# A change to a kernel

A Trainium2 kernel in raw Bass. Each change is traced through the code before it is run; then its result is given, and at the end why.

## The inputs

From the reference program:

~~~python
D_MODEL = 1024
BATCH = 1
SEQ = 256
DEPTH = 2
N_A_LAYERS = DEPTH // 2
N_B_LAYERS = DEPTH - N_A_LAYERS
MLSTM_HEADS = 4
MLSTM_INNER = 2 * D_MODEL
MLSTM_HEAD_DIM = MLSTM_INNER // MLSTM_HEADS
CONV_WIDTH = 4
MLSTM_CHUNK = 128
ATTN_HEADS = 16
ATTN_HEAD_DIM = D_MODEL // ATTN_HEADS
MOBA_BLOCK = 256
MOBA_TOPK = 3
MOBA_QCHUNK = 32
N_EXPERTS = 16
N_GROUPS = 4
EXPERTS_PER_GROUP = N_EXPERTS // N_GROUPS
MOE_TOPK = 2
D_FF_EXPERT = 512
MOE_ROW_BLOCK = 256
DEEPNORM_ALPHA = (2.0 * DEPTH) ** 0.25
DEEPNORM_BETA = (8.0 * DEPTH) ** -0.25
LN_EPS = 1e-5
N_MOD_PER_LAYER = 6
DEPTH_2 = 4
CHUNK = 64
N_MIXERS = 3
EPS = 1e-6
POOL_WINDOWS = (2, 4, 8, 16)
N_POOL_GROUPS = len(POOL_WINDOWS)
POOL_GROUP = D_MODEL // N_POOL_GROUPS
SB_HEAD_DIM = 64
SB_HEADS = D_MODEL // SB_HEAD_DIM
Q_BLOCK = 128
S5_GROUP = 16
S5_GROUPS = D_MODEL // S5_GROUP
S5_STATE = 64
S5_DT_MIN = 1e-3
S5_DT_MAX = 1e-1
MEM_LEN = 256
XA_HEADS = 4
XA_HEAD_DIM = D_MODEL // XA_HEADS
CONV_WIDTH_2 = 3
def setup_inputs(seed=0):
    out = dict(first_inputs(seed))
    for name, value in second_inputs(seed + 1).items():
        if name != "x":
            out[name + "_2"] = value
    return out
def setup_inputs(seed=0):
    import zlib
    import numpy as np
    out = dict(_drawn_inputs(seed))
    spreads = {}
    factors = {'a_gn_g': 8.0,
     'a_skip': 8.0,
     'pool_scale_2': 2.833,
     's5_a_re_2': 64.0,
     's5_a_im_2': 38.192,
     's5_log_dt_2': 38.888,
     's5_b_re_2': 53.048,
     's5_b_im_2': 53.584,
     's5_c_re_2': 54.856,
     's5_c_im_2': 53.768,
     'xa_norm_g_2': 8.0,
     'mem_norm_g_2': 8.0,
     'ffn_conv_b_2': 5.161,
     'final_norm_g_2': 7.629}
    for name, (base, spread) in spreads.items():
        noise = np.random.default_rng([zlib.crc32(name.encode()), seed]).standard_normal(out[name].shape)
        drawn = base * np.exp(spread * noise) if base else spread * noise
        out[name] = __import__('jax').numpy.asarray(drawn.astype(out[name].dtype))
    for name, factor in factors.items():
        out[name] = (out[name] * factor).astype(out[name].dtype)
    return out
~~~

## The kernel

This version passes the check below. Parts that the changes do not touch are left out, as marked.

~~~python
from contextlib import ExitStack
import numpy as np
import concourse.bass as bass
from concourse import mybir
F32 = mybir.dt.float32
F32R = mybir.dt.float32r
ALU = mybir.AluOpType
ACT = mybir.ActivationFunctionType
AX = mybir.AxisListType
P = 128
T = 256
TT = T // P
D = 1024
KD = D // P
# ... lines 15 to 18 left out
MH = 4
MI = 2 * D
MD = MI // MH
NM = MI // P
AH = 16
AD = D // AH
NE = 16
# ... lines 26 to 31 stand in the diff
SP = 64
SC = D // SG
NT5 = SG // 2
G5 = 4
NS5 = 32
XH = 4
XD = D // XH
# ... lines 39 to 41 left out
NSPLIT = 3
NARENA = 17000
SLOT = 2048
NB = 4
# ... lines 46 to 53 left out
NCOLS = 0
for _name, _n in COLS:
# ... lines 56 to 62 stand in the diff
    CONST_AT[_name] = NCONST
    NCONST += _n
ADA_REST = [(v, h) for v in (3, 4, 5, 6, 7, 12, 13, 8, 9, 10, 11) for h in range(4)]
def constants():
    out = np.zeros((P, NCONST), np.float32)
    i, j = np.arange(P)[:, None], np.arange(T)[None, :]
    def put(name, v):
        out[:, CONST_AT[name]:CONST_AT[name] + v.shape[1]] = v
# ... lines 71 to 77 left out
    put("past0", np.where(i < j, 1.0, 0.0))
    put("past1", np.where(i < j[:, :P], 1.0, 0.0))
    cnt = np.stack([1.0 / np.minimum(np.arange(1, T + 1), w) for w in WINDOWS]).reshape(1, -1)
# ... lines 81 to 86 stand in the diff
        self.sem, self.old, self.new, self.n = sem, old, new, 0
    def up(self, *name):
        self.n += 1
        if name:
            self.new[name] = self.n
        return 1
    def named(self, *name):
        self.new[name] = self.n
    def at(self, *name):
        return 1 if self.old is None else self.old[name]
class Waits:
    def __init__(self, eng):
        self.eng, self.met = eng, {}
    def wait_ge(self, sem, value):
        if value > 0 and self.met.get(id(sem), 0) < value:
            self.met[id(sem)] = value
            self.eng.wait_ge(sem, value)
class Book:
    def __init__(self):
        self.counts, self.units, self.unit_at, self.bank = {}, [], {}, {}
class Split:
    def __init__(self, hi, lo):
        self.hi, self.lo = hi, lo
    def __getitem__(self, key):
        return Split(self.hi[key], self.lo[key])
class Views:
    pass
def cols_of(w, c0, n):
    return w[:, c0:c0 + n].rearrange("(k p) n -> p k n", p=P)
def rows_of(w, k0, nk):
    return w[k0 * P:(k0 + nk) * P, :].rearrange("(k p) n -> p k n", p=P)
def row(v):
    return v.rearrange("(a n) -> a n", a=1).broadcast_to([P, v.shape[0]])
def build(nc, A, out, old):
    new = Book()
    ctx = ExitStack()
    with ctx:
        def sb(name, shape):
            return ctx.enter_context(nc.sbuf_tensor(name, shape, F32))
        def sem(name):
            return ctx.enter_context(nc.semaphore(name))
        def count(name):
            return Count(sem(name), None if old is None else old.counts[name], new.counts.setdefault(name, {}))
        ring = [sb(f"ring{i}", [P, SLOT]) for i in range(NSLOT)]
        parts, parts32 = [], []
        for i in range(NSPLIT):
            with nc.sbuf_tensor(f"parts{i}", [P, 2, SLOT], F32R) as part:
# ... lines 134 to 141 left out
        MOD = sb("MOD", [P, 112])
        WR = sb("WR", [P, KD, NE])
        BR = sb("BR", [P, NE])
# ... lines 145 to 150 stand in the diff
        ARENA = sb("ARENA", [P, NARENA])
        RT = sb("RT", [P, D])
        GATE = SHARED[:, :].rearrange("p (g n) -> p g n", g=4)
        MEMN = SHARED[:, 0:2048].rearrange("p (k t) -> p k t", k=KD)
        banks = [ctx.enter_context(nc.psum_tensor(f"bank{i}", [P, 512], F32)) for i in range(8)]
        sums = count("sums_done")
# ... lines 157 to 159 left out
        hi = count("high_parts_done")
        lo = count("low_parts_done")
# ... lines 162 to 168 left out
        def bank2(b):
            return banks[b][:, :].rearrange("p (a t) -> p a t", a=2)
        def const(name, n=None):
            a = CONST_AT[name]
            return CONST[:, a:a + (n or dict(CONSTS)[name])]
# ... lines 174 to 176 left out
        ident = const("ident")
        def bank_of(*key):
            return 4 if old is None else old.bank[key]
        units = [] if old is None else old.units
# ... lines 181 to 185 left out
        for layer in range(DEPTH2):
# ... lines 187 to 195 left out
        class Arena:
# ... lines 197 to 210 left out
            def take2(self, *shape, at=None):
                n = int(np.prod(shape))
                return Split(self.take(*shape, at=at, whole=ARENA_R),
                             self.take(*shape, at=None if at is None else at + n, whole=ARENA_R))
        def mlstm_tiles():
# ... lines 216 to 222 left out
            v.E, v.S, v.ST = a.take(3 * P), a.take(3 * P), a.take(3 * P)
            v.m, v.bn = a.take(16), a.take(TT * 6)
# ... lines 225 to 239 stand in the diff
            v.HT, v.KVH = a.take2(KD, T), a.take2(KD, T)
            v.q, v.k, v.v = a.take(KD, T), a.take(KD, T), a.take(TT, D)
            v.o = a.take2(KD, T, at=2 * KD * T)
# ... lines 243 to 303 left out
        ML, MO, MB, PO = mlstm_tiles(), moe_tiles(), moba_tiles(), pool_tiles()
        ST, XA, FN, S5 = stick_tiles(), cross_tiles(), ffn_tiles(), s5_tiles()
        def powers_steps(C, S, w, n, top):
            while n < top:
                shape = [P, C.shape[1], n]
                cn, sn = (v[:, :, n - 1:n].broadcast_to(shape) for v in (C, S))
                low, high = slice(0, n), slice(n, 2 * n)
# ... lines 311 to 320 left out
            return (m // 2) % 2 == 0
        block = ctx.enter_context(nc.Block())
# ... lines 323 to 330 stand in the diff
                    if before["m"] is None:
                        sp.wait_ge(sums.sem, before["taken"])
                    elif before["m"] % 3 == 2:
                        sp.wait_ge(plo.sem, low_value(before["m"]))
                    else:
                        sp.wait_ge(lo.sem, low_value(before["m"]))
                dst = ring[n % NSLOT][:, 0:size].rearrange("p (k n) -> p k n", k=k)
                eng.dma_start(dst, src).then_inc(slot_landed[n % NSLOT], 16)
# ... lines 339 to 353 stand in the diff
                    pe.wait_ge(slot_landed[n % NSLOT], 16 * (n // NSLOT + 1))
                    return ring[n % NSLOT][:, 0:size].rearrange("p (k n) -> p k n", k=k)
                if m % 3 == 2:
                    pe.wait_ge(plo.sem, low_value(m))
                else:
                    pe.wait_ge(lo.sem, low_value(m))
                return Split(*(parts[m % NSPLIT][:, i, 0:size].rearrange("p (k n) -> p k n", k=k) for i in range(2)))
# ... lines 361 to 368 stand in the diff
            def next_bank(*key):
# ... lines 370 to 376 stand in the diff
                    eng.matmul(o, l.hi, r.lo, start=False, stop=False)
                    return eng.matmul(o, l.lo, r.hi, start=False, stop=stop)
                return eng.matmul(o, l, r, start=start, stop=stop)
            def transposes(b, pairs, *key):
                for at, src in pairs:
                    m, w = src.shape[0], src.shape[1]
                    last = eng.transpose(banks[b][0:w, at:at + m], src, ident[0:m, 0:m])
                last.then_inc(sums.sem, sums.up(*key))
            def to_channels(w, src, nk, n_out, counter, *key):
                for n in range(0, n_out, 2):
                    b = next_bank(*key, n)
                    for j in range(2):
                        for k in range(nk):
                            last = mm(bank2(b)[:, j, :], w[:, k, (n + j) * P:(n + j + 1) * P], src[:, k, :],
                                      k == 0, k == nk - 1)
                    last.then_inc(sums.sem, sums.up(*key, n))
                    frees(b, counter, *key, n)
                taken()
            def to_tokens(w, src, nk, first, end, k0, *key):
                for t in range(TT):
                    for h in range(2):
# ... lines 398 to 400 left out
                        for k in range(nk):
                            last = mm(banks[b][:, :], src[:, k0 + k, t * P:(t + 1) * P],
                                      w[:, k, h * 512:(h + 1) * 512], first and k == 0, end and k == nk - 1)
                        if end:
                            last.then_inc(sums.sem, sums.up(*key, b))
                        else:
                            last.then_inc(sums.sem, sums.up())
# ... lines 408 to 415 left out
            def ada_step(v, h):
# ... lines 417 to 422 left out
                last.then_inc(sums.sem, sums.up("ada", v, h))
                frees(b, vector, "ada", v, h)
                taken()
            def ada_more(n=1):
                for _ in range(n):
                    if ada_rest:
                        ada_step(*ada_rest.pop(0))
# ... lines 430 to 487 left out
            def mlstm():
# ... lines 489 to 505 left out
                last.then_inc(sums.sem, sums.up("gates"))
                frees(b, vector, "gates")
                pe.wait_ge(vector.sem, vector.at("gates"))
                pe.wait_ge(landed["ident"], 16)
# ... lines 510 to 521 left out
                for h in range(MH):
# ... lines 523 to 534 left out
                    last.then_inc(sums.sem, sums.up("qk", h))
# ... lines 536 to 538 left out
                    pe.wait_ge(vector.sem, vector.at("weights", h))
# ... lines 540 to 542 left out
                    pe.wait_ge(scalar.sem, scalar.at("turned", h))
# ... lines 544 to 546 left out
                    for t in range(TT):
                        b = next_bank("hh", h, t)
                        for k in range(t + 1):
                            blk = (0, 1)[t] if k == 0 else 2
                            last = mm(banks[b][:, :], ML.ST[:, blk * P:(blk + 1) * P],
                                      v[:, (0, 1)[t] if k == 0 else 0, :], k == 0, k == t)
                        last.then_inc(sums.sem, sums.up("hh", h, t))
# ... lines 554 to 564 left out
                for s in range(8):
                    w = take(("mlstm_out", s), rows_of(A["a_w_out"], 2 * s, 2), False)
                    to_tokens(w, ML.xc, 2, s == 0, s == 7, 2 * s, "mlstm_out")
# ... lines 568 to 575 stand in the diff
                b = next_bank(*key, "router")
                for t in range(TT):
                    for k in range(KD):
                        last = mm(banks[b][:, t * NE:(t + 1) * NE], MO.H[:, k, t * P:(t + 1) * P], WR[:, k, :],
# ... lines 580 to 615 stand in the diff
                ada_more(4)
                channels(X, vector, "moba")
# ... lines 618 to 640 left out
                def values(g):
# ... lines 642 to 645 left out
                    last.then_inc(sums.sem, sums.up("moba_o", g))
# ... lines 647 to 660 left out
            def early_keys(layer, which):
                pe.wait_ge(vector.sem, vector.at("memory_parts", layer))
# ... lines 663 to 665 left out
            def pool_mixer(layer):
# ... lines 667 to 672 left out
                for t in range(TT):
                    for g in range(4):
# ... lines 675 to 680 left out
                        if g % 2:
                            last.then_inc(sums.sem, sums.up("pool", layer, b))
# ... lines 683 to 809 left out
                    pe.wait_ge(vector.sem, vector.at("memory_parts", layer))
# ... lines 811 to 853 left out
                def up(s):
                    w = take(("ffn_g", layer, s), cols_of(w_up, FF + s * 256, 256))
                    to_channels(w, FN.HT, KD, 2, vector, "ffn_g", layer, s)
                    w = take(("ffn_u", layer, s), cols_of(w_up, s * 256, 256))
                    to_channels(w, FN.HT, KD, 2, vector, "ffn_u", layer, s)
                def down(s):
                    w = take(("ffn_d", layer, s), rows_of(w_dn, 2 * s, 2))
                    pe.wait_ge(vector.sem, vector.at("ffn_hid", layer, s))
                    to_tokens(w, FN.hids[(s // 2) % 3], 2, s == 0, s == KF // 2 - 1, 2 * (s % 2), "ffn_y", layer)
                    sums.named("ffn_down", layer, s)
# ... lines 864 to 887 left out
        def _(eng):
# ... lines 889 to 903 left out
            def low_part(n):
# ... lines 905 to 907 left out
                gp.wait_ge(hi.sem, m + 1)
                eng.tensor_tensor(p[:, 1, 0:size], w, p[:, 0, 0:size].bitcast(F32), ALU.subtract) \
                    .then_inc(plo.sem, 1)
            def ada_more(n=1):
                for _ in range(n):
                    if ada_rest:
                        low_ahead(("ada", *ada_rest.pop(0)))
# ... lines 915 to 943 left out
            def moe(layer):
                key = ("moe", layer)
                ada_more(4)
                load_norm(layer, 1, "ln%d" % (2 * layer), "done")
# ... lines 948 to 965 stand in the diff
            def values(*key, halves=range(2)):
                for s in halves:
# ... lines 968 to 989 left out
            def recurrence(layer):
# ... lines 991 to 998 left out
                def make_table(g):
                    gp.wait_ge(scalar.sem, scalar.at("s5_start", g))
                    C, S = S5.tables[g % 2]
# ... lines 1002 to 1061 left out
        def _(eng):
# ... lines 1063 to 1090 left out
                    sc.wait_ge(sums.sem, before["taken"])
                eng.copy(p[:, 0, 0:size], w).then_inc(hi.sem, 1)
            def order():
                sc.wait_ge(scalar.sem, scalar.n - lag[0])
            def act(o, i, f, *name, bias=0.0, scale=1.0, acc=None):
                order()
                eng.activation(o, i, f, bias=bias, scale=scale, accum_out=acc).then_inc(scalar.sem, scalar.up(*name))
            def copy(o, i, *name):
                order()
                eng.copy(o, i).then_inc(scalar.sem, scalar.up(*name))
# ... lines 1101 to 1103 left out
            def ada_more(n=1):
                for _ in range(n):
                    if ada_rest:
                        high_ahead(("ada", *ada_rest.pop(0)))
# ... lines 1108 to 1119 left out
            def split_high(dst, src, *name, scale=1.0):
                act(dst.hi, src, ACT.Identity, *name, scale=scale)
# ... lines 1122 to 1160 left out
            def mlstm():
# ... lines 1162 to 1175 left out
                for h in range(MH):
                    ada_more(3)
                    E = ML.E
# ... lines 1179 to 1187 left out
                    sc.wait_ge(sums.sem, sums.at("turned", h))
# ... lines 1189 to 1202 left out
                scalar.named("end", "mlstm")
            def moe(layer):
# ... lines 1205 to 1243 stand in the diff
                            for k in range(0, KD, 4):
# ... lines 1245 to 1256 stand in the diff
                fence("moe", 0)
                ada_more(4)
                for t in range(TT):
                    for k in range(0, KD, 4):
                        ks, cs = slice(k, k + 4), slice(t * P, (t + 1) * P)
                        sc.wait_ge(vector.sem, vector.at("moba", "modulated", t, k))
# ... lines 1263 to 1302 left out
            def memory_parts(layer):
                sc.wait_ge(scalar.sem, scalar.n)
                for k in range(KD):
                    split_high(XA.MG[:, k, :], MEMN[:, k, :], "memory_high", layer, k,
                               scale=col("mem_norm_g_2", 8 * layer + k))
# ... lines 1308 to 1362 left out
            def s5(layer):
# ... lines 1364 to 1380 left out
                def start_table(g):
# ... lines 1382 to 1385 left out
                    C, S = S5.tables[g % 2]
# ... lines 1387 to 1510 left out
        def _(eng):
# ... lines 1512 to 1534 left out
            def order():
                ve.wait_ge(vector.sem, vector.n - lag[0])
            def copy(o, i, *name):
                order()
                eng.tensor_copy(o, i).then_inc(vector.sem, vector.up(*name))
            def tt(o, a, b, op, *name):
                order()
                eng.tensor_tensor(o, a, b, op).then_inc(vector.sem, vector.up(*name))
            def ts(o, a, s1, s2, op0, op1, *name):
                order()
                if s2 is None:
                    eng.tensor_scalar(o, a, s1, None, op0).then_inc(vector.sem, vector.up(*name))
                else:
                    eng.tensor_scalar(o, a, s1, s2, op0, op1).then_inc(vector.sem, vector.up(*name))
# ... lines 1549 to 1555 left out
            def reduce(o, i, op, *name, negate=False):
                order()
                if negate:
                    eng.tensor_reduce(o, i, AX.X, op, negate=True).then_inc(vector.sem, vector.up(*name))
                else:
                    eng.tensor_reduce(o, i, AX.X, op).then_inc(vector.sem, vector.up(*name))
# ... lines 1562 to 1588 left out
            def ada_more(n=1):
                for _ in range(n):
                    if ada_rest:
                        ada_step(*ada_rest.pop(0))
            def split_low(dst, src, scale, *name):
                stt(dst.lo, src, scale, dst.hi.bitcast(F32), ALU.mult, ALU.subtract, *name)
# ... lines 1595 to 1678 left out
            def mlstm():
# ... lines 1680 to 1727 left out
                for h in range(MH):
                    ada_more(3)
                    bg, bs = bank_of("gate_rows", h), bank_of("qk", h)
                    E, S = ML.E, ML.S
# ... lines 1732 to 1782 left out
            def moe(layer):
                key = ("moe", layer)
                v = 6 * layer + 3
                fence(*(("mlstm",) if layer == 0 else ("moba",)))
# ... lines 1787 to 1801 stand in the diff
                ve.wait_ge(sums.sem, sums.at(*key, "router"))
                reduce(c2[:, 0:2], L, ALU.max)
                tt(pr, L, wide(c2[:, 0:2]), ALU.subtract, *key, "router")
                vector.named(*key, "logits")
                ve.wait_ge(scalar.sem, scalar.at(*key, "exp"))
# ... lines 1807 to 1826 left out
                ts(w1g, gmw, NEG, -NEG, ALU.mult, ALU.add)
                tt(sel, sel, w1, ALU.add)
# ... lines 1829 to 1869 stand in the diff
            def moba():
                fence("moe", 0)
                ada_more(4)
                for t in range(TT):
                    for k in range(0, KD, 4):
                        ks, cs = slice(k, k + 4), slice(t * P, (t + 1) * P)
                        ve.wait_ge(sums.sem, sums.at("moba", t, k))
                        modulated(t, k, 7, 6, MB.tmp, "moba")("moba", "modulated", t, k)
                        ve.wait_ge(scalar.sem, scalar.at("moba", "high", t, k))
# ... lines 1879 to 2007 left out
            def s5(layer):
# ... lines 2009 to 2067 left out
                V, PR = S5.V, S5.PR
# ... lines 2069 to 2252 left out
    _, names = program(None)
    nc, _ = program(names)
    r = run_bass_kernel_spmd(nc, [arrays], core_ids=[0])
    return r.results[0]["out_0"].reshape(1, T, D)
~~~

## The check

Each version is built for the chip and then run in the instruction-level simulator with its race detector on. The run must end, and the outputs must be finite and agree with the reference within bounds. A version can fail by a data race, a semaphore race, a deadlock, NaN or inf, wrong values, a read of memory that it has not written, or a refusal by the build. The simulator fills memory that was never written with NaN and refuses most reads of bytes that still belong to an earlier tile.

## Change 1, to the kernel above

~~~diff
--- before.py
+++ after.py
@@ -26,6 +26,7 @@
 NG = 4
 EG = NE // NG
 FE = 512
+NU = NE + 3
 DEPTH2 = 4
 WINDOWS = (2, 4, 8, 16)
 SG = 64
@@ -56,7 +57,8 @@
     COL_AT[_name] = NCOLS
     NCOLS += _n
 CONSTS = [("ident", 128), ("dist0", 128), ("dist1", 256), ("causal", 128), ("later", 128), ("negone", 128),
-          ("ones", 128), ("past0", 256), ("past1", 128), ("count", 4 * T), ("prio16", 16), ("prio4", 4)]
+          ("ones", 128), ("past0", 256), ("past1", 128), ("count", 4 * T), ("prio16", 16), ("prio4", 4),
+          ("place", 128), ("slot", 1)]
 CONST_AT = {}
 NCONST = 0
 for _name, _n in CONSTS:
@@ -81,6 +83,8 @@
     put("count", np.broadcast_to(cnt, (P, 4 * T)))
     put("prio16", np.broadcast_to(np.arange(16, 0, -1.0), (P, 16)))
     put("prio4", np.broadcast_to(np.arange(4, 0, -1.0), (P, 4)))
+    put("place", np.broadcast_to(np.arange(1, P + 1.0), (P, P)))
+    put("slot", i + 1.0)
     return out
 class Count:
     def __init__(self, sem, old, new):
@@ -145,6 +149,7 @@
         WIF = sb("WIF", [P, NM, 2 * MH])
         CSIL = sb("CSIL", [P, KD])
         STAT = sb("STAT", [P, 64])
+        BUSY = ctx.enter_context(nc.sbuf_tensor("BUSY", [P, 4], mybir.dt.int32))
         SCR = sb("SCR", [P, P])
         with nc.sbuf_tensor("ARENA_R", [P, NARENA], F32R) as ARENA_R:
             pass
@@ -225,15 +230,25 @@
             return v
         def moe_tiles():
             v, a = Views(), Arena()
-            v.H, v.HT = a.take(KD, T), a.take2(KD, T)
-            v.pr, v.sel, v.w1, v.w2, v.comb = (a.take(TT, NE) for _ in range(5))
+            x = a.take(3, 2 * KD * P, whole=ARENA_R)
+            v.XS = [Split(*(x[:, n, i * KD * P:(i + 1) * KD * P].rearrange("p (k s) -> p k s", k=KD)
+                            for i in range(2))) for n in range(3)]
+            v.XB = [x[:, n, :].rearrange("p (i k s) -> p i k s", i=2, k=KD) for n in range(3)]
+            v.mem = a.take(TT, D, at=2 * 2 * KD * P)
+            v.HR = a.take2(TT, D)
+            v.SIL = [a.take(FE) for _ in range(2)]
+            v.HID = a.take2(4, P)
+            v.H = a.take(KD, T, at=a.at)
+            v.Y = a.take2(D)
+            v.S = a.take(TT, 2 * P, whole=ARENA_R)
+            v.ST = [a.take(T, whole=ARENA_R) for _ in range(4)]
+            v.pr, v.sel, v.w1, v.w2 = (a.take(TT, NE) for _ in range(4))
+            v.place, v.comb = a.take(TT, NU), a.take(TT, NU)
+            v.weight = a.take(4)
             v.c2 = a.take(4)
             v.pairs, v.gs, v.gm = a.take(TT * NG, 6), a.take(TT, NG), a.take(TT, NG)
-            v.HID = [a.take2(4, T) for _ in range(2)]
-            v.CB = [a.take(T) for _ in range(2)]
-            v.SGT = [a.take(2, T) for _ in range(2)]
-            v.PR = [a.take(2, T) for _ in range(2)]
-            v.mem = a.take(TT, D)
+            v.load, v.top = a.take(NE), a.take(8)
+            v.most, v.pick, v.busy = a.take(3, NE), a.take(3, NE), a.take(4)
             return v
         def moba_tiles():
             v, a = Views(), Arena()
@@ -323,8 +338,15 @@
         @block.sync
         def _(eng):
             sp = Waits(eng)
+            busiest = {}
             for n, u in enumerate(units):
                 src = u["src"]
+                if u["spill"]:
+                    layer, o = u["spill"]
+                    if (layer, o) not in busiest:
+                        sp.wait_ge(vector.sem, vector.at("moe", layer, "busiest"))
+                        busiest[layer, o] = eng.value_load(BUSY[0:1, o:o + 1], min_val=0, max_val=NE - 1)
+                    src = u["pick"](busiest[layer, o])
                 k, size = src.shape[1], src.shape[1] * src.shape[2]
                 if n >= NSLOT:
                     before = units[n - NSLOT]
@@ -339,15 +361,15 @@
         @block.tensor
         def _(eng):
             pe = Waits(eng)
-            freed = [None] * 8
+            freed = [[] for _ in range(8)]
             turn = [0]
             split_count = [0]
             ada_rest = list(ADA_REST)
-            def take(key, src, split=True):
+            def take(key, src, split=True, spill=None, pick=None):
                 n = len(new.units)
                 m = split_count[0] if split else None
                 split_count[0] += split
-                new.units.append({"src": src, "m": m, "taken": 1})
+                new.units.append({"src": src, "m": m, "taken": 1, "spill": spill, "pick": pick})
                 new.unit_at[key] = n
                 k, size = src.shape[1], src.shape[1] * src.shape[2]
                 if not split:
@@ -361,8 +383,7 @@
             def taken():
                 new.units[-1]["taken"] = sums.n
             def bank(b, *key):
-                if freed[b]:
-                    counter, name = freed[b]
+                for counter, name in freed[b]:
                     pe.wait_ge(counter.sem, counter.at(*name))
                 new.bank[key] = b
                 return b
@@ -370,7 +391,7 @@
                 turn[0] = (turn[0] + 1) % 4
                 return bank(4 + turn[0], *key)
             def frees(b, counter, *name):
-                freed[b] = (counter, name)
+                freed[b] = [(counter, name)]
             def mm(o, l, r, start, stop):
                 if isinstance(l, Split):
                     eng.matmul(o, l.hi, r.hi, start=start, stop=False)
@@ -568,8 +589,8 @@
                 residual_banks("ln0")
                 sums.named("end", "mlstm")
             def moe(layer):
+                key = ("moe", layer)
                 ada_more(4)
-                key = ("moe", layer)
                 channels(X, vector, *key)
                 pe.wait_ge(landed["wr"], 16)
                 pe.wait_ge(vector.sem, vector.at(*key, "h"))
@@ -580,36 +601,127 @@
                                   k == 0, k == KD - 1)
                 last.then_inc(sums.sem, sums.up(*key, "router"))
                 frees(b, vector, *key, "router")
-                def up(e):
-                    for n in range(2):
-                        w = take((*key, "gate", e, n), cols_of(A["moe_w_gate"][layer, e], 256 * n, 256))
-                        to_channels(w, MO.HT, KD, 2, scalar, *key, "gate", e, n)
-                        if n == 0:
-                            pe.wait_ge(vector.sem, vector.at(*key, "comb"))
-                            b = next_bank(*key, "cb", e)
+                for t in range(TT):
+                    for k in range(0, KD, 4):
+                        b = next_bank(*key, "back", t, k)
+                        transposes(b, [(j * P, MO.H[:, k + j, t * P:(t + 1) * P]) for j in range(4)],
+                                   *key, "back", t, k)
+                        frees(b, vector, *key, "back", t, k)
+                before, ones = const("past0")[:, 0:P], const("ones")
+                pe.wait_ge(vector.sem, vector.at(*key, "mask"))
+                b = next_bank(*key, "places")
+                o = banks[b]
+                mm(o[:, 0:NE], before, MO.w1[:, 0, :], True, True)
+                mm(o[:, NE:2 * NE], ones, MO.w1[:, 0, :], True, False)
+                mm(o[:, NE:2 * NE], before, MO.w1[:, 1, :], False, True)
+                mm(o[:, 2 * NE:3 * NE], ones, MO.w1[:, 0, :], True, False)
+                mm(o[:, 2 * NE:3 * NE], ones, MO.w1[:, 1, :], False, True) \
+                    .then_inc(sums.sem, sums.up(*key, "places"))
+                frees(b, vector, *key, "load")
+                def gather(p, ks):
+                    n = min(2, NU - 2 * p) * P
+                    for k in ks:
+                        b = next_bank(*key, "in", p, k)
+                        pe.wait_ge(vector.sem, vector.at(*key, "one_hot", p))
+                        for i, part in enumerate((MO.HR.hi, MO.HR.lo)):
                             for t in range(TT):
-                                last = mm(banks[b][:, t * P:(t + 1) * P],
-                                          MO.comb[:, t, e:e + 1].broadcast_to([P, P]), ident, True, True)
-                            last.then_inc(sums.sem, sums.up(*key, "cb", e))
-                            frees(b, scalar, *key, "cb", e)
-                        w = take((*key, "up", e, n), cols_of(A["moe_w_up"][layer, e], 256 * n, 256))
-                        to_channels(w, MO.HT, KD, 2, vector, *key, "up", e, n)
-                        if n and layer == 0 and e < 12:
-                            ada_more()
-                def down(e):
-                    for s in range(2):
-                        w = take((*key, "down", e, s), rows_of(A["moe_w_down"][layer, e], 2 * s, 2))
-                        pe.wait_ge(vector.sem, vector.at(*key, "hid", e, 1))
-                        to_tokens(w, MO.HID[e % 2], 2, e == 0 and s == 0, e == NE - 1 and s == 1, 2 * s, *key, "y")
-                    sums.named(*key, "down", e)
-                for e in range(NE):
-                    up(e)
-                    if layer == 1 and e == 3:
+                                last = eng.matmul(banks[b][:, i * T:i * T + n], part[:, t, k * P:(k + 1) * P],
+                                                  MO.S[:, t, 0:n], start=t == 0, stop=t == TT - 1)
+                        last.then_inc(sums.sem, sums.up(*key, "in", p, k))
+                        frees(b, vector if k % 2 else scalar, *key, "in", p, k)
+                def places(u):
+                    b = next_bank(*key, "meta", u)
+                    pe.wait_ge(vector.sem, vector.at(*key, "comb" if u < NE else "spill"))
+                    for t in range(TT):
+                        mm(banks[b][:, t * P:(t + 1) * P], MO.place[:, t, u:u + 1].broadcast_to([P, P]), ident,
+                           True, True)
+                    at = u % 2 * P
+                    for t in range(TT):
+                        last = mm(banks[b][:, T:T + 1], MO.S[:, t, at:at + P].bitcast(F32), MO.comb[:, t, u:u + 1],
+                                  t == 0, t == TT - 1)
+                    last.then_inc(sums.sem, sums.up(*key, "meta", u))
+                    frees(b, vector, *key, "meta", u)
+                def weights(name, u, j):
+                    w = A["moe_w_" + name]
+                    k0, nk = (2 * j, 2) if name == "down" else (4 * j, 4)
+                    pick = lambda e: rows_of(w[layer, e], k0, nk)
+                    if u < NE:
+                        return take((*key, name, u, j), pick(u))
+                    return take((*key, name, u, j), pick(0), spill=(layer, u - NE), pick=pick)
+                def up(name, u):
+                    b = next_bank(*key, name, u)
+                    pe.wait_ge(scalar.sem, scalar.at(*key, "in", u // 2, KD - 2))
+                    pe.wait_ge(vector.sem, vector.at(*key, "in", u // 2, KD - 1))
+                    for j in range(2):
+                        w = weights(name, u, j)
+                        for k in range(4):
+                            last = mm(banks[b][:, :], MO.XS[u % 3][:, 4 * j + k, :], w[:, k, :],
+                                      j == 0 and k == 0, j == 1 and k == 3)
+                        last.then_inc(sums.sem, sums.up(*((*key, name, u) if j else ())))
+                        taken()
+                    frees(b, scalar if name == "gate" else vector, *key, name, u)
+                def turn(u):
+                    pe.wait_ge(vector.sem, vector.at(*key, "up", u))
+                    b = next_bank(*key, "turned", u)
+                    transposes(b, [(j * P, MO.SIL[u % 2][:, j * P:(j + 1) * P]) for j in range(4)],
+                               *key, "turned", u)
+                    frees(b, vector, *key, "hid", u)
+                def down(u):
+                    bs = [next_bank(*key, "out", u, h) for h in range(2)]
+                    pe.wait_ge(vector.sem, vector.at(*key, "hid", u))
+                    for j in range(2):
+                        w = weights("down", u, j)
+                        for h, b in enumerate(bs):
+                            for k in range(2):
+                                last = mm(banks[b][:, :], MO.HID[:, 2 * j + k, :], w[:, k, h * 512:(h + 1) * 512],
+                                          j == 0 and k == 0, j == 1 and k == 1)
+                            last.then_inc(sums.sem, sums.up(*((*key, "out", u, h) if j else ())))
+                            if j:
+                                frees(b, vector, *key, "out", u, h)
+                        taken()
+                def scatter(u):
+                    for h in range(2):
+                        pe.wait_ge(vector.sem, vector.at(*key, "out", u, h))
+                    for t in range(TT):
+                        for h in range(2):
+                            b = 2 * t + h
+                            if u == 0:
+                                bank(b, *key, "y", b)
+                            for i, y in enumerate((MO.Y.hi, MO.Y.lo)):
+                                last = eng.matmul(banks[b][:, :], MO.ST[u % 4][:, t * P:(t + 1) * P],
+                                                  y[:, h * 512:(h + 1) * 512], start=u == 0 and i == 0,
+                                                  stop=u == NU - 1 and i == 1)
+                            if u == NU - 1:
+                                last.then_inc(sums.sem, sums.up(*key, "y", b))
+                    if u < NU - 1:
+                        last.then_inc(sums.sem, sums.up(*key, "scattered", u))
+                gather(0, range(KD))
+                places(0)
+                places(1)
+                for u in range(-1, NU):
+                    if u + 1 < NU:
+                        up("gate", u + 1)
+                    if u < 0 and layer == 1:
                         channels(MO.mem, scalar, "mem")
-                    if e:
-                        down(e - 1)
-                sums.named(*key, "last_up")
-                down(NE - 1)
+                    if u >= 0:
+                        turn(u)
+                    if u >= 1:
+                        scatter(u - 1)
+                    if u + 1 < NU:
+                        up("up", u + 1)
+                    if u == NU - 2:
+                        sums.named(*key, "last_up")
+                    if u >= 0:
+                        down(u)
+                    p = (u + 3) // 2
+                    if 2 * p < NU:
+                        gather(p, range(4) if u % 2 else range(4, KD))
+                        if u % 2 == 0:
+                            for n in range(2 * p, min(2 * p + 2, NU)):
+                                places(n)
+                    if layer == 0 and 0 <= u < 12:
+                        ada_more()
+                scatter(NU - 1)
                 residual_banks("ln%d" % (2 * layer + 1))
                 sums.named("end", "moe", layer)
             def moba():
@@ -948,18 +1060,13 @@
                 if layer == 1:
                     gp.wait_ge(sums.sem, sums.at("end", "moba"))
                     load("mem", MO.mem, A["mem_2"].rearrange("(t p) n -> p t n", p=P))
-                def down(e):
-                    for s in range(2):
-                        low_ahead((*key, "down", e, s))
-                for e in range(NE):
-                    for n in range(2):
-                        low_ahead((*key, "gate", e, n))
-                        low_ahead((*key, "up", e, n))
-                        if n and layer == 0 and e < 12:
-                            ada_more()
-                    if e:
-                        down(e - 1)
-                down(NE - 1)
+                for u in range(-1, NU):
+                    for name, n in (("gate", u + 1), ("up", u + 1), ("down", u)):
+                        for j in range(2):
+                            if 0 <= n < NU:
+                                low_ahead((*key, name, n, j))
+                    if layer == 0 and 0 <= u < 12:
+                        ada_more()
             def project(*key, units_=range(4)):
                 for s in units_:
                     low_ahead((*key, s))
@@ -1205,39 +1312,32 @@
                 key = ("moe", layer)
                 fence(*(("mlstm",) if layer == 0 else ("moba",)))
                 ada_more(4)
+                sc.wait_ge(vector.sem, vector.at(*key, "logits"))
+                act(MO.pr, MO.pr, ACT.Exp, *key, "exp")
                 for t in range(TT):
                     for k in range(0, KD, 4):
-                        ks, cs = slice(k, k + 4), slice(t * P, (t + 1) * P)
-                        sc.wait_ge(vector.sem, vector.at(*key, "modulated", t, k))
-                        split_high(MO.HT[:, ks, cs], MO.H[:, ks, cs], *key, "high", t, k)
-                sc.wait_ge(vector.sem, vector.at(*key, "logits"))
-                act(MO.pr, MO.pr, ACT.Exp, *key, "exp")
-                def up(e):
-                    i = e % 2
-                    for n in range(2):
-                        high_ahead((*key, "gate", e, n))
-                        sc.wait_ge(sums.sem, sums.at(*key, "gate", e, n, 0))
-                        if e:
-                            sc.wait_ge(vector.sem, vector.at(*key, "hid", e - 1, n))
-                        act(MO.SGT[n], bank2(bank_of(*key, "gate", e, n, 0)), ACT.Silu, *key, "gate", e, n, 0)
-                        if n == 0:
-                            sc.wait_ge(sums.sem, sums.at(*key, "cb", e))
-                            if e >= 2:
-                                sc.wait_ge(vector.sem, vector.at(*key, "hid", e - 2, 1))
-                            copy(MO.CB[i], banks[bank_of(*key, "cb", e)][:, 0:T], *key, "cb", e)
-                        high_ahead((*key, "up", e, n))
-                        if n and layer == 0 and e < 12:
-                            ada_more()
-                        sc.wait_ge(vector.sem, vector.at(*key, "product", e, n))
-                        if e >= 2:
-                            sc.wait_ge(sums.sem, sums.at(*key, "down", e - 2))
-                        split_high(MO.HID[i][:, 2 * n:2 * n + 2, :], MO.PR[n], *key, "hid_high", e, n)
-                def down(e):
-                    for s in range(2):
-                        high_ahead((*key, "down", e, s))
-                for e in range(NE):
-                    up(e)
-                    if layer == 1 and e == 3:
+                        sc.wait_ge(sums.sem, sums.at(*key, "back", t, k))
+                        split_high(MO.HR[:, t, k * P:(k + 4) * P], banks[bank_of(*key, "back", t, k)][:, :],
+                                   *key, "back", t, k)
+                def gather(p, ks):
+                    for k in ks[::2]:
+                        sc.wait_ge(sums.sem, sums.at(*key, "in", p, k))
+                        both = banks[bank_of(*key, "in", p, k)][:, :].rearrange("p (i u s) -> p i u s", i=2, u=2)
+                        n = min(2, NU - 2 * p)
+                        for i in range(n):
+                            copy(MO.XB[(2 * p + i) % 3][:, :, k, :], both[:, :, i, :],
+                                 *((*key, "in", p, k) if i == n - 1 else ()))
+                gather(0, range(KD))
+                for u in range(-1, NU):
+                    if u + 1 < NU:
+                        for j in range(2):
+                            high_ahead((*key, "gate", u + 1, j))
+                        sc.wait_ge(sums.sem, sums.at(*key, "gate", u + 1))
+                        if u >= 1:
+                            sc.wait_ge(sums.sem, sums.at(*key, "turned", u - 1))
+                        act(MO.SIL[(u + 1) % 2], banks[bank_of(*key, "gate", u + 1)][:, :], ACT.Silu,
+                            *key, "gate", u + 1)
+                    if u < 0 and layer == 1:
                         sc.wait_ge(landed["mem"], 16)
                         rms_scalar(MO.mem, "mem")
                         for t in range(TT):
@@ -1245,12 +1345,32 @@
                                 sc.wait_ge(sums.sem, sums.at("mem", t, k))
                                 copy(MEMN[:, k:k + 4, t * P:(t + 1) * P],
                                      banks[bank_of("mem", t, k)][:, :].rearrange("p (a b) -> p a b", a=4), "mem", t, k)
-                    if e:
-                        down(e - 1)
-                if layer == 1:
-                    sc.wait_ge(sums.sem, sums.at(*key, "last_up"))
-                    memory_parts(0)
-                down(NE - 1)
+                    if u >= 0:
+                        sc.wait_ge(sums.sem, sums.at(*key, "turned", u))
+                        if u >= 1:
+                            sc.wait_ge(sums.sem, sums.at(*key, "out", u - 1, 1))
+                        split_high(MO.HID, banks[bank_of(*key, "turned", u)][:, :].rearrange("p (k s) -> p k s", k=4),
+                                   *key, "hid_high", u)
+                    if u + 1 < NU:
+                        for j in range(2):
+                            high_ahead((*key, "up", u + 1, j))
+                    if u >= 0:
+                        for j in range(2):
+                            high_ahead((*key, "down", u, j))
+                        for h in range(2):
+                            sc.wait_ge(sums.sem, sums.at(*key, "out", u, h))
+                            if u >= 1:
+                                sc.wait_ge(sums.sem, sums.at(*key, "scattered", u - 1))
+                            split_high(MO.Y[:, h * 512:(h + 1) * 512], banks[bank_of(*key, "out", u, h)][:, :],
+                                       *key, "out_high", u, h)
+                    p = (u + 3) // 2
+                    if 2 * p < NU:
+                        gather(p, range(4) if u % 2 else range(4, KD))
+                    if layer == 0 and 0 <= u < 12:
+                        ada_more()
+                    if u == NU - 2 and layer == 1:
+                        sc.wait_ge(sums.sem, sums.at(*key, "last_up"))
+                        memory_parts(0)
                 residual("ln%d" % (2 * layer + 1))
                 scalar.named("end", "moe", layer)
             def moba():
@@ -1787,15 +1907,12 @@
                 ada_more(4)
                 for t in range(TT):
                     for k in range(0, KD, 4):
-                        ks, cs = slice(k, k + 4), slice(t * P, (t + 1) * P)
                         ve.wait_ge(sums.sem, sums.at(*key, t, k))
                         add = modulated(t, k, v + 1, v, MO.H, *key)
                         vector.named(*key, t, k)
                         add(*key, "modulated", t, k)
-                        ve.wait_ge(scalar.sem, scalar.at(*key, "high", t, k))
-                        split_low(MO.HT[:, ks, cs], MO.H[:, ks, cs], 1.0)
                 vector.named(*key, "h")
-                pr, sel, w1, w2, comb, c2 = MO.pr, MO.sel, MO.w1, MO.w2, MO.comb, MO.c2
+                pr, sel, w1, w2, c2 = MO.pr, MO.sel, MO.w1, MO.w2, MO.c2
                 pairs, gs, gm = MO.pairs, MO.gs, MO.gm
                 wide = lambda x, n=NE: x.unsqueeze(2).broadcast_to([P, TT, n])
                 L = banks[bank_of(*key, "router")][:, 0:TT * NE].rearrange("p (t e) -> p t e", t=TT)
@@ -1829,41 +1946,103 @@
                 first_max(w1, sel, NE, "prio16")
                 stt(sel, w1, -2.0 * NEG, sel, ALU.mult, ALU.add)
                 first_max(w2, sel, NE, "prio16")
-                tt(w1, w1, w2, ALU.add)
-                tt(comb, w1, pr, ALU.mult)
-                reduce(c2[:, 0:2], comb, ALU.add)
+                tt(w1, w1, w2, ALU.add, *key, "mask")
+                for t in range(TT):
+                    for k in range(0, KD, 4):
+                        ve.wait_ge(scalar.sem, scalar.at(*key, "back", t, k))
+                        split_low(MO.HR[:, t, k * P:(k + 4) * P], banks[bank_of(*key, "back", t, k)][:, :], 1.0,
+                                  *key, "back", t, k)
+                place, comb, load = MO.place, MO.comb, MO.load
+                ve.wait_ge(sums.sem, sums.at(*key, "places"))
+                at = banks[bank_of(*key, "places")]
+                stt(place[:, :, 0:NE], at[:, 0:2 * NE].rearrange("p (t e) -> p t e", t=TT), 1.0, w1,
+                    ALU.add, ALU.mult)
+                stt(load, at[:, 2 * NE:3 * NE], 32.0, const("prio16"), ALU.mult, ALU.add, *key, "load")
+                def one_hot(p):
+                    n = min(2, NU - 2 * p)
+                    if p:
+                        ve.wait_ge(sums.sem, sums.at(*key, "meta", 2 * p - 1))
+                    for t in range(TT):
+                        tt(MO.S[:, t, 0:n * P].rearrange("p (u s) -> p u s", u=n),
+                           const("place").unsqueeze(1).broadcast_to([P, n, P]),
+                           place[:, t, 2 * p:2 * p + n].unsqueeze(2).broadcast_to([P, n, P]), ALU.is_equal,
+                           *((*key, "one_hot", p) if t else ()))
+                def gather(p, ks):
+                    for k in ks[1::2]:
+                        ve.wait_ge(sums.sem, sums.at(*key, "in", p, k))
+                        both = banks[bank_of(*key, "in", p, k)][:, :].rearrange("p (i u s) -> p i u s", i=2, u=2)
+                        n = min(2, NU - 2 * p)
+                        for i in range(n):
+                            copy(MO.XB[(2 * p + i) % 3][:, :, k, :], both[:, :, i, :],
+                                 *((*key, "in", p, k) if i == n - 1 else ()))
+                def places(u):
+                    o = banks[bank_of(*key, "meta", u)]
+                    ve.wait_ge(sums.sem, sums.at(*key, "meta", u))
+                    tt(MO.ST[u % 4], o[:, 0:T], const("slot").broadcast_to([P, T]), ALU.is_equal)
+                    copy(MO.weight[:, u % 4:u % 4 + 1], o[:, T:T + 1], *key, "meta", u)
+                one_hot(0)
+                tt(comb[:, :, 0:NE], w1, pr, ALU.mult)
+                reduce(c2[:, 0:2], comb[:, :, 0:NE], ALU.add)
                 recip(c2[:, 0:2], c2[:, 0:2])
-                tt(comb, comb, wide(c2[:, 0:2]), ALU.mult, *key, "comb")
-                def up(e):
-                    i = e % 2
-                    for n in range(2):
-                        low_ahead((*key, "gate", e, n))
-                        low_ahead((*key, "up", e, n))
-                        b = bank_of(*key, "up", e, n, 0)
-                        ve.wait_ge(sums.sem, sums.at(*key, "up", e, n, 0))
-                        ve.wait_ge(scalar.sem, scalar.at(*key, "cb", e))
-                        tt(MO.PR[n], bank2(b), MO.CB[i].unsqueeze(1).broadcast_to([P, 2, T]), ALU.mult,
-                           *key, "up", e, n, 0)
-                        if n and layer == 0 and e < 12:
-                            ada_more()
-                        ve.wait_ge(scalar.sem, scalar.at(*key, "gate", e, n, 0))
-                        tt(MO.PR[n], MO.PR[n], MO.SGT[n], ALU.mult, *key, "product", e, n)
-                        ve.wait_ge(scalar.sem, scalar.at(*key, "hid_high", e, n))
-                        split_low(MO.HID[i][:, 2 * n:2 * n + 2, :], MO.PR[n], 1.0, *key, "hid", e, n)
-                def down(e):
-                    for s in range(2):
-                        low_ahead((*key, "down", e, s))
-                for e in range(NE):
-                    up(e)
-                    if layer == 1 and e == 3:
+                tt(comb[:, :, 0:NE], comb[:, :, 0:NE], wide(c2[:, 0:2]), ALU.mult, *key, "comb")
+                gather(0, range(KD))
+                places(0)
+                places(1)
+                def spill():
+                    most, pick = MO.most, MO.pick
+                    order()
+                    eng.max(MO.top, load).then_inc(vector.sem, vector.up())
+                    tt(most, load.unsqueeze(1).broadcast_to([P, 3, NE]),
+                       MO.top[:, 0:3].unsqueeze(2).broadcast_to([P, 3, NE]), ALU.is_equal)
+                    tt(pick, most, const("prio16").unsqueeze(1).broadcast_to([P, 3, NE]), ALU.mult)
+                    reduce(MO.busy[:, 0:3], pick, ALU.add)
+                    ts(BUSY[:, 0:3], MO.busy[:, 0:3], -1.0, float(NE), ALU.mult, ALU.add, *key, "busiest")
+                    for t in range(TT):
+                        for x in (place, comb):
+                            tt(pick, most, x[:, t, 0:NE].unsqueeze(1).broadcast_to([P, 3, NE]), ALU.mult)
+                            reduce(x[:, t, NE:NU], pick, ALU.add)
+                    ts(place[:, :, NE:NU], place[:, :, NE:NU], float(-P), None, ALU.add, None, *key, "spill")
+                for u in range(-1, NU):
+                    p = (u + 3) // 2
+                    if u % 2 and 2 * p < NU:
+                        one_hot(p)
+                    if u + 1 < NU:
+                        for j in range(2):
+                            low_ahead((*key, "gate", u + 1, j))
+                    if u < 0 and layer == 1:
                         ve.wait_ge(landed["mem"], 16)
                         rms(MO.mem, MO.mem, None, "mem")
-                    if e:
-                        down(e - 1)
-                if layer == 1:
-                    ve.wait_ge(sums.sem, sums.at(*key, "last_up"))
-                    memory_parts(0)
-                down(NE - 1)
+                    if u >= 0:
+                        ve.wait_ge(scalar.sem, scalar.at(*key, "hid_high", u))
+                        split_low(MO.HID, banks[bank_of(*key, "turned", u)][:, :].rearrange("p (k s) -> p k s", k=4),
+                                  1.0, *key, "hid", u)
+                    if u + 1 < NU:
+                        for j in range(2):
+                            low_ahead((*key, "up", u + 1, j))
+                        ve.wait_ge(scalar.sem, scalar.at(*key, "gate", u + 1))
+                        ve.wait_ge(sums.sem, sums.at(*key, "up", u + 1))
+                        sil, n = MO.SIL[(u + 1) % 2], (u + 1) % 4
+                        stt(sil, banks[bank_of(*key, "up", u + 1)][:, :], MO.weight[:, n:n + 1], sil, ALU.mult,
+                            ALU.mult, *key, "up", u + 1)
+                    if u >= 0:
+                        for j in range(2):
+                            low_ahead((*key, "down", u, j))
+                        for h in range(2):
+                            ve.wait_ge(scalar.sem, scalar.at(*key, "out_high", u, h))
+                            split_low(MO.Y[:, h * 512:(h + 1) * 512], banks[bank_of(*key, "out", u, h)][:, :], 1.0,
+                                      *key, "out", u, h)
+                    if 2 * p < NU:
+                        gather(p, range(4) if u % 2 else range(4, KD))
+                        if u % 2 == 0:
+                            for n in range(2 * p, min(2 * p + 2, NU)):
+                                places(n)
+                    if u == 0:
+                        spill()
+                    if layer == 0 and 0 <= u < 12:
+                        ada_more()
+                    if u == NU - 2 and layer == 1:
+                        ve.wait_ge(sums.sem, sums.at(*key, "last_up"))
+                        memory_parts(0)
                 residual(2 * layer + 1, "ln%d" % (2 * layer + 1), ((layer, 1), (*key, "y")),
                          ("moba",) if layer == 0 else ("second",))
                 vector.named("end", "moe", layer)
~~~

### Trace

1. The hunks, in order.
   - Constants: `NU = 19`, and `place` (128 columns) and `slot` (1 column) appended.
   - `BUSY`, int32 [P, 4].
   - `moe_tiles` relaid, with three XS buffers, HR, one S, four ST, SIL, HID and Y; `mem` lies inside the XS area and H over Y.
   - Sync: a `value_load` of the busiest experts.
   - `take` carries `spill` and `pick`, and `freed` becomes lists.
   - PE, Pool, ACT and DVE get new MoE loops over u = -1..18.

2. Space in the arena. x takes 3*2048 = 6144 columns and HR brings 10240. SIL gives 11264 and HID 12288. H sits at 12288 through `at=a.at`, and Y takes 2048 to 14336. S gives 14848, ST 15872, four masks 16000, `place` and `comb` 16076, and the small tiles end at 16272, under 17000. This reads `at=` as not advancing the cursor; the body of `take` is left out. CONST and BUSY add about 532 bytes per partition, and the full SBUF total cannot be formed.

3. Does every routed token get a slot? There are 512 assignments, so four experts over 128 would need 516. At most three overflow, each to at most 256, and three spill units cover them. `past0[:,0:P]` as stationary counts earlier tokens, and adding 1 then multiplying by w1 gives 1..256 or 0. For t=1 the `ones` product adds the first half. The spill place is that minus 128, so unrouted tokens hold -128 and match nothing. `load = count*32 + prio16` is free of ties, so `max` picks three distinct experts. BUSY = 16 - prio = e.

4. The PSUM groups in the `places` bank: columns 0:16 close, 16:32 starts and adds, then 32:48. The Trainium skill's PSUM page says a first matmul clears the bits of the whole bank, but each earlier group is finished by then. In `gather`, i=0 closes before i=1. In `places(u)`, the two 128-column groups close before column 256 is accumulated. The y groups stay open in banks 0-3 alone, while temporaries rotate over 4-7. No open sum loses its bits.

5. Is S overwritten early? `one_hot(1)` waits for `meta 1`, which follows gather(0) and both `places` calls on PE. `one_hot(2)` at u=1 waits for `meta 3`, issued at u=0 after the second half of gather(1). `one_hot(9)` at u=15 waits for `meta 17`, issued at u=14. PE increments on matmuls, which complete in program order. Closed.

6. XS by thirds. At u=-1 gather(1) fills XS[2] and XS[0] for units 2 and 3; unit 0's gate and up matmuls precede it on PE, and each copy waits for `"in", 1, k`. At u=1 units 4 and 5 go to XS[1] and XS[2], and unit 2 was consumed at the top of that trip. At u=16 the rest of unit 18 goes to XS[0], used at u=17. `up` waits on both k=6 (scalar) and k=7 (vector), the last copies of each engine.

7. `mem` aliases 4096:6144, which is XS[2]. gather(0) writes only XS[0] and XS[1]. On layer 1 the norm and `channels(MO.mem...)` come at u=-1 before gather(1) on PE, so the copies into XS[2] follow the last read. Its DMA waits for `sums.at("end", "moba")`.

8. Does `memory_parts(0)` overwrite live MoE data? The cross tiles are left out. Formerly the area released at `last_up` was H plus HT, columns 0:6144. Now `last_up` comes after unit 18's up product, so XS, the same 0:6144, is dead. The released range is identical.

9. ST and weight. ST[0] is rewritten for unit 4 at u=2 after `meta 4`; scatter(0) and scatter(1) are earlier on PE. weight[0] was last read for unit 0 on the same engine. SIL waits for `turned u-1`, HID.hi for `out u-1, 1`, and Y.hi for `scattered u-1`, with u-1 at most 17, where that name exists. Y over H: the `back` transposes finish long before Y.

10. Bank conflicts between readers: vector waits for scalar's `back`, `hid_high` and `out_high` before reading the same bank. `in` banks have one reader each, by parity of k, and `frees` names that reader. Each trip's gate, turned, up, out0, out1 and in banks are freed by an action earlier in the consumers' loops.

11. Could the split queues disagree? PE takes gate(u+1), up(u+1), down(u), ada. Pool, scalar and vector name the same sequence, and all handle u=-1 and u=18 by range. Scalar's `hid_high u` needs `turned u`, which needs vector `up u` from the prior trip. PE's `up(u+1)` needs only `out u-1`. No cycle appears; the lookahead helpers are left out.

12. Spill weights. Sync reads BUSY after `"busiest"`, produced at u=0, while spill units are far behind in the queue. Layer 1's rewrite follows layer 0's loaded weights through PE. `pick` applies `rows_of` to a runtime index bounded 0..15. Sizes are 4*512 and 2*1024 = 2048 = SLOT. The units hold APs from the first pass, as their `src` does.

13. Operand legality: S, ST and Y are written through F32R views, S is bitcast to F32 beside fp32 `comb`, and stationary broadcasts read SBUF. `place` and `load` each use one PSUM input. Pool touches no PSUM. `BUSY` takes a whole-number int32 conversion.

14. `freed` as lists: `frees` writes `[(counter, name)]` and `bank` iterates. Any direct assignment elsewhere would be in left-out lines; none is printed. `past0` on PE is reached after `mask`, itself behind vector's constant reads; the constant loads are left out.

15. The algebra: gather gives [channel, slot], up gives [slot, 512] scaled by the slot's weight, turning gives [feature, slot], down gives [slot, D], and ST scatters to [token, D]. That equals the dense weighted sum. The riskiest access is the rewrite of the single S buffer, closed by the wait on `"meta", 2 * p - 1`. The forecast is a pass, with doubt resting on unprinted helpers and the runtime-indexed DMA.

Verdict before the run: it passes the check (chance of passing: 77 in 100).

### Result

The version passed the check. It also gave the right result on a Trainium2 chip.

## Why change 1 passed

A near version failed with a data race:

~~~text
PsumBankConflict: PSUM bank conflict (core 0): DVE READ(bank6) and the earlier Activation READ(bank6) both use PSUM bank 6, partitions 0-31, and nothing orders them: the earlier instruction is Activation instruction #79 and engine DVE is only synchronized with Activation instructions through #78.
Prior Instruction I-18535 : ACT TensorCopy wait:S[scalar_done]>=75 out=[dt.float32r@ARENA_R_set:[[17000, 128], [1024, 2], [1, 128]]] in=[dt.float32@bank6_set:[[512, 128], [256, 2], [1, 128]]]  update:S[scalar_done]++1
[cut]
~~~

From that version to this one:

~~~diff
--- before.py
+++ after.py
@@ -629,7 +629,5 @@
                                                   MO.S[:, t, 0:n], start=t == 0, stop=t == TT - 1)
                         last.then_inc(sums.sem, sums.up(*key, "in", p, k))
-                        frees(b, scalar, *key, "in", p, k)
-                        if n > P:
-                            freed[b].append((vector, (*key, "in", p, k)))
+                        frees(b, vector if k % 2 else scalar, *key, "in", p, k)
                 def places(u):
                     b = next_bank(*key, "meta", u)
@@ -653,8 +651,6 @@
                 def up(name, u):
                     b = next_bank(*key, name, u)
-                    for k in (0, KD - 1):
-                        pe.wait_ge(scalar.sem, scalar.at(*key, "in", u // 2, k))
-                        if u % 2:
-                            pe.wait_ge(vector.sem, vector.at(*key, "in", u // 2, k))
+                    pe.wait_ge(scalar.sem, scalar.at(*key, "in", u // 2, KD - 2))
+                    pe.wait_ge(vector.sem, vector.at(*key, "in", u // 2, KD - 1))
                     for j in range(2):
                         w = weights(name, u, j)
@@ -1325,8 +1321,11 @@
                                    *key, "back", t, k)
                 def gather(p, ks):
-                    for k in ks:
+                    for k in ks[::2]:
                         sc.wait_ge(sums.sem, sums.at(*key, "in", p, k))
                         both = banks[bank_of(*key, "in", p, k)][:, :].rearrange("p (i u s) -> p i u s", i=2, u=2)
-                        copy(MO.XB[2 * p % 3][:, :, k, :], both[:, :, 0, :], *key, "in", p, k)
+                        n = min(2, NU - 2 * p)
+                        for i in range(n):
+                            copy(MO.XB[(2 * p + i) % 3][:, :, k, :], both[:, :, i, :],
+                                 *((*key, "in", p, k) if i == n - 1 else ()))
                 gather(0, range(KD))
                 for u in range(-1, NU):
@@ -1970,9 +1969,11 @@
                            *((*key, "one_hot", p) if t else ()))
                 def gather(p, ks):
-                    if 2 * p + 1 < NU:
-                        for k in ks:
-                            ve.wait_ge(sums.sem, sums.at(*key, "in", p, k))
-                            both = banks[bank_of(*key, "in", p, k)][:, :].rearrange("p (i u s) -> p i u s", i=2, u=2)
-                            copy(MO.XB[(2 * p + 1) % 3][:, :, k, :], both[:, :, 1, :], *key, "in", p, k)
+                    for k in ks[1::2]:
+                        ve.wait_ge(sums.sem, sums.at(*key, "in", p, k))
+                        both = banks[bank_of(*key, "in", p, k)][:, :].rearrange("p (i u s) -> p i u s", i=2, u=2)
+                        n = min(2, NU - 2 * p)
+                        for i in range(n):
+                            copy(MO.XB[(2 * p + i) % 3][:, :, k, :], both[:, :, i, :],
+                                 *((*key, "in", p, k) if i == n - 1 else ()))
                 def places(u):
                     o = banks[bank_of(*key, "meta", u)]
~~~

The easiest place to break was the evacuation of the `"in"` banks. Each holds the high and low parts of one k for up to two units.

In the near version ACT copied `both[:, :, 0, :]` and DVE copied `both[:, :, 1, :]` of the same bank, each after only the same wait, `sums.at(*key, "in", p, k)`. PE waited for both readers before reusing the bank, but neither reader waited for the other. The message shows the ACT read of bank 6 with pattern `[256, 2], [1, 128]`, and DVE synchronized only through Activation instruction #78, not #79. The DVE instruction is cut, so its identity as the matching `gather` copy is likely.

Disjoint columns do not help. The message names bank 6 and partitions 0-31, not columns, and the Trainium skill's PSUM page states that ScalarE and VectorE reads of one bank and quadrant collide on the chip, reads against reads included.

This version gives each bank one reader: `for k in ks[::2]` on ACT and `for k in ks[1::2]` on DVE, each copying every unit that the bank holds. `frees(b, vector if k % 2 else scalar, ...)` names that reader, and `up` waits for `KD - 2` on scalar and `KD - 1` on vector. The `back`, `turned` and `out` banks have two readers, but DVE first waits for `back`, `hid_high` or `out_high` on scalar.

The trace in hindsight. Step 10 decided it: "`in` banks have one reader each, by parity of k".
Step 6 is false in "At u=-1 gather(1) fills XS[2] and XS[0]": that trip covers k 0 to 3, and k 4 to 7 follow at u=0. Its "At u=1 units 4 and 5 go to XS[1] and XS[2]" likewise covers only k 0 to 3, the rest coming at u=2.
Step 11 is false in "`up(u+1)` needs only `out u-1`": `up` also waits for the two `"in"` copies, its bank and its weights.
Steps 2, 7, 8, 11, 13 and 14 leaned on left-out helpers, tiles or loads, or on an assumed int32 conversion. The pass settles the space, the build, the lookahead order and the runtime-indexed DMA for the tested inputs.

To carry over. When a change splits the evacuation of one PSUM bank between ScalarE and VectorE, check that the two readers are ordered with each other, since disjoint columns and a matmul that waits for both do not order them. Giving each bank a single reader closes it, if the bank's release and the consumer's waits follow the same split.
